# A change to a kernel

A Trainium2 kernel in raw Bass. Each change is traced through the code before it is run; then its result is given, and at the end why.

## The inputs

From the reference program:

~~~python
D_MODEL = 2048
BATCH = 1
SEQ = 256
DEPTH = 1
PLE_DIM = 256
EPS = 1e-6
GM_CHUNK = 128
GM_GROUP_DIM = 128
GM_GROUPS = D_MODEL // 256
GM_WIDTH = GM_GROUPS * GM_GROUP_DIM
DN_HEAD_DIM = 128
DN_HEADS = D_MODEL // DN_HEAD_DIM
DN_WIDTH = DN_HEADS * DN_HEAD_DIM
DN_CONV = 4
DN_CHUNK = 64
D_FF = ((-(-(8 * D_MODEL) // 3) + 255) // 256) * 256
IN_SIZES = (2 * GM_WIDTH, 3 * DN_WIDTH, DN_WIDTH, DN_HEADS, DN_HEADS, 2 * D_MODEL)
IN_WIDTH = sum(IN_SIZES)
IN_SPLIT_POINTS = tuple(int(c) for c in np.cumsum(IN_SIZES)[:-1])
kernel_name = "hybrid_gmlp_gated_deltanet_block"
~~~

The reference program's inputs, by name, type and shape:

~~~text
x: float32 [1, 256, 2048]
p: float32 [1, 1, 256, 256]
norm_mix: float32 [1, 2048]
w_in: float32 [1, 2048, 14368]
gm_v_norm: float32 [1, 1024]
gm_w_s: float32 [1, 8, 128, 128]
gm_b_s: float32 [1, 8, 128]
dn_conv_w: float32 [1, 4, 6144]
dn_a_log: float32 [1, 16]
dn_dt_bias: float32 [1, 16]
dn_out_norm: float32 [1, 128]
w_branch_a: float32 [1, 1024, 2048]
w_branch_b: float32 [1, 2048, 2048]
w_out: float32 [1, 2048, 2048]
norm_ffn: float32 [1, 2048]
w_gate_up: float32 [1, 2048, 11264]
w_down: float32 [1, 5632, 2048]
ple_norm: float32 [1, 2048]
w_ple_gate: float32 [1, 2048, 2048]
w_ple_proj: float32 [1, 256, 2048]
norm_final: float32 [2048]
~~~

## The kernel

This version passes the check below. Parts that the changes do not touch are left out, as marked.

~~~python
import itertools
import numpy as np
import concourse.bass as bass
from concourse import mybir
F32 = mybir.dt.float32
F32R = mybir.dt.float32r
ACT = mybir.ActivationFunctionType
ALU = mybir.AluOpType
ds = bass.ds
P = 128
SEQ = 256
D = 2048
TILES = SEQ // P
KD = D // P
HEADS = 16
GROUP = 4
NGROUPS = HEADS // GROUP
GM = 1024
GMT = GM // P
FF = 5632
KF = FF // P
PLE = 256
COLS = 256
WIDE = 512
HALF_K = 4
WIDE_K = 2
# ... lines 27 to 30 left out
BIG = 1e30
HID = D // P // HALF_K
HGM = GM // P // HALF_K
# ... lines 34 to 39 stand in the diff
BLK_U, BLK_V, BLK_Q, BLK_K, BLK_DV, BLK_Z, BLK_GA, BLK_GB = 0, 2, 4, 8, 12, 16, 20, 24
C_MIX, C_FFN, C_PLE, C_GMV, C_DNO, C_CONV = 0, 16, 32, 48, 56, 57
NCOL = C_CONV + 4 * 48
# ... lines 43 to 50 stand in the diff
    H0[_name], PER[_name], U0[_name] = _h, _per, (tuple(_u), _uses)
    _h += _n * _per
    _u = [_u[0] + _n * _uses[0], _u[1] + _n * _uses[1]]
# ... lines 54 to 56 left out
for _name, _n, _low in (("qkvz", 8 * NGROUPS, 7 * NGROUPS), ("u", 4, 4), ("ffn", 2 * FB, 2 * FB)):
    E0[_name], L0[_name] = _e, _l
    _e, _l = _e + _n, _l + _low
def half_of(phase, i, n):
    return H0[phase] + PER[phase] * i + n
# ... lines 62 to 68 stand in the diff
    cursor = [(nc.sbuf_base + 63) // 64 * 64]
    def at(name, shape, dt, offset=None):
        size = int(np.prod(shape[1:])) * 4
# ... lines 72 to 75 left out
    def sem(name):
        return nc.alloc_semaphore(name)
# ... lines 78 to 80 left out
    xT = at("xT", [P, KD, SEQ], F32)
    ax = at("ax", [P, KD, 2, SEQ], F32R)
    ahi, alo = ax[:, :, 0], ax[:, :, 1]
    region = cursor[0]
    cursor[0] += 2 * KF * SEQ * 4
    def shared(name, shape, dt, kib):
        return at(name, shape, dt, offset=region + int(kib * 1024))
# ... lines 88 to 103 left out
    diag = shared("diag", [P, 8, 32], F32, 73)
    vnew = shared("vnew", [P, 8, P], F32, 74)
    p32 = shared("p32", [P, 8, 32], F32, 78)
# ... lines 107 to 118 stand in the diff
    g1 = shared("g1", [48, SEQ], F32, 71)
    g2 = shared("g2", [48, SEQ], F32, 72)
    mask_m = shared("mask_m", [P, P], F32, 85)
    mask_q = shared("mask_q", [P, P], F32, 85.5)
    bg = shared("bg", [80, SEQ], F32, 86)
    ident = shared("ident", [P, P], F32, 87)
    ya = shared("ya", [P, GMT, 2, SEQ], F32R, 72)
    yahi, yalo = ya[:, :, 0], ya[:, :, 1]
    yb = shared("yb", [P, KD, 2, SEQ], F32R, 40)
    ybhi, yblo = yb[:, :, 0], yb[:, :, 1]
    mx = shared("mx", [P, KD, 2, SEQ], F32R, 0)
    mhi, mlo = mx[:, :, 0], mx[:, :, 1]
# ... lines 131 to 140 stand in the diff
    hv = at("hv", [48, 3], F32)
    tok = at("tok", [P, 5, TILES, HEADS], F32)
    length = at("length", [P, 3, 8], F32)
# ... lines 144 to 152 left out
    sqsum = at("sqsum", [P, 2, SEQ], F32)
# ... lines 154 to 157 left out
    mixed = squares
# ... lines 159 to 162 left out
    acc = [nc.alloc_psum_tensor(f"acc{n}", [P, 2, WIDE], F32) for n in range(2)]
    ps = [nc.alloc_psum_tensor(f"ps{n}", [P, 2, WIDE], F32) for n in range(2)]
    psf = [x[:].rearrange("p a n -> p (a n)") for x in ps]
    def heads(flat, width):
        return flat.rearrange("p (h n) -> p h n", n=width)
    accv = [a[:].rearrange("p m (q n) -> p m q n", q=2) for a in acc]
    spare = [x[:].rearrange("p m (q n) -> p m q n", q=2) for x in ps]
    psv = [heads(x, SEQ) for x in psf]
    psq = [heads(x, P) for x in psf]
    raw_in = [sem(f"raw_in{n}") for n in range(RING)]
    hi_done, lo_done, half_used = sem("hi_done"), sem("lo_done"), sem("half_used")
    acc_read = [sem(f"acc_read{n}") for n in range(2)]
    cols_in, x_in, ba_in, gm_in, gm_bias_in = (sem("cols_in"), [sem(f"x_in{n}") for n in range(5)], sem("ba_in"), sem("gm_in"),
                                                sem("gm_bias_in"))
    x_again = sem("x_again")
    pool_step, waits_carried = sem("pool_step"), sem("waits_carried")
    consts_made, wba_split = sem("consts_made"), sem("wba_split")
    sq_added, sq_summed, mean_inv, r_done = sem("sq_added"), sem("sq_summed"), sem("mean_inv"), sem("r_done")
# ... lines 181 to 184 left out
    low_taken, part_summed, pw_low = sem("low_taken"), sem("part_summed"), sem("pw_low")
    pre_done, conv_mac, conv_done, conv_silu = sem("pre_done"), sem("conv_mac"), sem("conv_done"), sem("conv_silu")
# ... lines 187 to 199 left out
    o_squared, o_scaled, diagT_in, eye_made, diag_turned = sem("o_squared"), sem("o_scaled"), sem("diagT_in"), sem("eye_made"), sem("diag_turned")
    gm_masked, v_gelu, v_mean, v_root, v_normed = sem("gm_masked"), sem("v_gelu"), sem("v_mean"), sem("v_root"), sem("v_normed")
    u_scaled, u_gelu, sv_out, sv_biased, ya_dve, ya_hi, ya_lo = (sem("u_scaled"), sem("u_gelu"), sem("sv_out"), sem("sv_biased"),
# ... lines 203 to 216 stand in the diff
    OUT_DVE, OUT_ACT, OUT_POOL, OUT_LAST = slice(0, 704), slice(704, 1536), slice(1536, 1792), slice(1792, D)
    def out_rows(m, part):
        return out_d[m * P:(m + 1) * P, part]
    def load_half(sp, src, row, h, n):
        if not (isinstance(h, int) and h < RING):
            sp.wait_ge(lo_done, h - RING + 1)
        sp.dma_start(raw[:, n % RING], src[ds(row, P), :].rearrange("p (k n) -> p k n", k=HALF_K)).then_inc(raw_in[n % RING], 16)
    def split_hi(act, phase, i, n):
# ... lines 225 to 227 left out
        act.wait_ge(raw_in[s], i * (16 * PER[phase] // RING) + 16 * (H0[phase] // RING + (n + LEAD) // RING + 1))
        if not (isinstance(h, int) and h < RING):
            act.wait_ge(half_used, h - RING + 1)
        nc.scalar.activation(whi[:, s], raw[:, s], ACT.Copy).then_inc(hi_done, 1)
    def split_lo(dve, phase, i, n):
# ... lines 233 to 236 left out
        nc.vector.tensor_tensor(wlo[:, s], raw[:, s], whi[:, s].bitcast(F32), ALU.subtract).then_inc(lo_done, 1)
# ... lines 238 to 245 left out
    def use_half(pe, phase, i, n, buf, first, last, h, x, rows=False, into=acc, low_first=False):
        s = n % RING
        if rows:
            pe.wait_ge(hi_done, half_of(phase, i, n) + 1)
# ... lines 250 to 254 left out
            pe.wait_ge(lo_done, half_of(phase, i, n) + 1)
# ... lines 256 to 259 left out
        else:
            def high(begin, end):
                pe.wait_ge(hi_done, half_of(phase, i, n) + 1)
# ... lines 263 to 307 left out
    def acc_free(pe, phase, i, buf, n):
        u = use_of(phase, i, buf, n)
        if not (isinstance(u, int) and u == 0):
            pe.wait_ge(acc_read[buf], u)
    def acc_full(eng, phase, i, end):
        eng.wait_ge(half_used, half_of(phase, i, end))
# ... lines 314 to 321 left out
    def carry_wait(eng):
        eng.sem_inc(waits_carried, 1)
    def bc(ap, n):
        return ap.unsqueeze(2).to_broadcast([ap.shape[0], ap.shape[1], n])
    def over(r, n):
        return r.unsqueeze(1).to_broadcast([r.shape[0], n, r.shape[1]])
    def piece(ap, j):
        return ap[:, 2 * j:2 * j + 2]
    def tiles(ap, blk):
        return ap[:, ds(2 * blk, 2)]
    X_PARTS = (slice(0, 2), slice(2, 4), slice(4, 8), slice(8, 12), slice(12, 16))
    with nc.Block() as block:
        @block.sync
        def _(sp):
            for c, part in enumerate(X_PARTS):
                sp.dma_start(xT[:, part], xT_d[:, part]).then_inc(x_in[c], 16)
                if c < RING:
                    load_half(sp, win, (BLK_V * HWIDE + c) * P, c, c)
            sp.dma_start(wba_sb[:], wba).then_inc(ba_in, 16)
            sp.dma_start(hv[32:48, 0:2], hv_d).then_inc(ba_in, 16)
# ... lines 342 to 346 left out
            with sp.Fori(0, NGROUPS) as g:
                w_in_block("qkvz", g, BLK_K + g, 0)
                w_in_block("qkvz", g, BLK_Q + g, HWIDE)
                w_in_block("qkvz", g, BLK_DV + g, 2 * HWIDE)
                w_in_block("qkvz", g, BLK_Z + g, 3 * HWIDE)
            w_in_block("u", 0, BLK_U, 0)
            w_in_block("u", 0, BLK_U + 1, HWIDE)
            with sp.Fori(0, MB) as i:
                for w, row, halves, n0 in ((win, BLK_GA * HWIDE, HWIDE, 0), (win, BLK_GB * HWIDE, HWIDE, HWIDE),
# ... lines 356 to 364 stand in the diff
                        for n in range(HID):
# ... lines 366 to 373 stand in the diff
                load_half(sp, wpg, n * P, half_of("ple", 0, n), n)
            for m in range(TILES):
                sp.wait_ge(out_dve, 2 * m + 1)
                sp.dma_start(out_rows(m, OUT_DVE), xtok[:, m, OUT_DVE]).then_inc(stored, 16)
                sp.wait_ge(out_dve, 2 * m + 2)
                sp.wait_ge(out_pool, m + 1)
                last = slice(OUT_POOL.start, OUT_LAST.stop)
                sp.dma_start(out_rows(m, last), xtok[:, m, last]).then_inc(stored, 16)
            sp.wait_ge(stored, 16 * 3 * TILES)
        @block.gpsimd
        def _(pool):
            g = nc.gpsimd
            def chain(ins, value):
                ins.then_inc(pool_step, 1)
                pool.wait_ge(pool_step, value)
            g.memset(ones[:], 1.0).then_inc(consts_made, 1)
            chain(g.memset(ident[:], 0.0), 1)
            g.affine_select(out=ident[:], in_=ident[:], compare_op=ALU.not_equal, fill=1.0, base=0,
                            pattern=[[-1, P]], channel_multiplier=1).then_inc(consts_made, 1)
            chain(g.memset(mask_m[:], 0.0), 2)
            g.affine_select(out=mask_m[:], in_=mask_m[:], compare_op=ALU.is_gt, fill=BIG, base=0,
                            pattern=[[-1, P]], channel_multiplier=1).then_inc(consts_made, 1)
            chain(g.memset(mask_q[:], 0.0), 3)
            g.affine_select(out=mask_q[:], in_=mask_q[:], compare_op=ALU.is_ge, fill=-BIG, base=0,
                            pattern=[[1, P]], channel_multiplier=-1).then_inc(consts_made, 1)
# ... lines 399 to 409 left out
            for q in range(8):
                pool.wait_ge(x0_sq, q + 1)
                g.tensor_tensor(sqsum[:], sqsum[:], piece(t[1], q % 2), ALU.add).then_inc(sq_added, 1)
# ... lines 413 to 434 left out
            def keep_k(n):
                pool.wait_ge(conv_silu, n)
                carry_wait(pool)
                g.tensor_copy(kend[:], conv[1][:, :, P:SEQ]).then_inc(k_kept, 1)
            keep_k(1)
            v0 = 4
# ... lines 441 to 445 left out
                pool.wait_ge(delta_out, 5 * d + 3)
                keep_k(2 * d + 3)
                square_o(d)
# ... lines 449 to 454 stand in the diff
            pool.dma_start(praw, pT_d).then_inc(p_in, 16)
            square_o(NGROUPS - 1)
            pool.wait_ge(delta_out, 5 * NGROUPS - 1)
            pool.dma_start(gmb[:].rearrange("p g n -> p (g n)"), gmb_d.to_broadcast([P, GM])).then_inc(gm_bias_in, 16)
            pool.wait_ge(gm_in, 16)
# ... lines 460 to 480 stand in the diff
                    pool.wait_ge(ff_silu, 2 * i + j + 1)
                    g.tensor_tensor(piece(t[1], j), piece(t[0], j), over(R[:], 2), ALU.mult).then_inc(ff_gate, 1)
# ... lines 483 to 491 stand in the diff
                    pool.wait_ge(ple_sq, 2 * u + m + 1)
                    x = xtok[:, m, c:c + w]
# ... lines 494 to 500 left out
        def _(pe):
            mm = nc.tensor.matmul
            def gemm(phase, i, n0, halves, buf, use, x, rows=False, after=None, h0=0):
                acc_free(pe, phase, i, buf, use)
                for n in range(halves):
                    use_half(pe, phase, i, n0 + n, buf, n == 0, n == halves - 1, h0 + n, x, rows)
                    if after and n in after:
                        after[n]()
            def gemm_pairs(phase, i, n0, halves, buf, use, x):
                acc_free(pe, phase, i, buf, use)
                for n in range(0, halves - 1, 2):
                    use_pair(pe, phase, i, n0 + n, buf, n == 0, n + 2 == halves, n, x, low_now())
                if halves % 2:
                    use_half(pe, phase, i, n0 + halves - 1, buf, False, True, halves - 1, x, low_first=low_now())
# ... lines 515 to 524 left out
            def r_columns():
                pe.wait_ge(r_done, 1)
# ... lines 527 to 676 left out
            def group(g, d):
                for p in range(8):
                    after = {n: (lambda fs: lambda: [f() for f in fs])(fs) for n, fs in stages(d, g, p * HID, HID).items()}
# ... lines 680 to 683 left out
            gemm("v", 0, 0, HWIDE, 0, 0, ax, rows=True,
                 after={0: x_part(1), 1: x_part(2), 3: x_part(3), 5: x_part(4)})
# ... lines 686 to 689 left out
            def spatial():
                pe.wait_ge(v_normed, TILES)
                pe.wait_ge(gm_masked, 1)
                pe.wait_ge(delta_act, 3 * NGROUPS)
                for x in (4, 5, 6, 7, 0, 1, 2, 3):
                    if x == 0:
                        pe.wait_ge(ps_free, NGROUPS + 1)
# ... lines 697 to 699 left out
            def last_steps(n0, width):
                return {n: (lambda fs: lambda: [f() for f in fs])(fs) for n, fs in stages(NGROUPS - 1, None, n0, width).items()}
            for p in range(4):
                gemm("u", 0, p * HID, HID, p % 2, p // 2, ax, after=last_steps(p * HID, HID))
            def operand_ready(done, last):
                return lambda: pe.wait_ge(done, last)
            def turn_mix(blk):
# ... lines 707 to 713 stand in the diff
                gemm("mix", i, HWIDE, HWIDE, 1, 0, ax, rows=True)
                if ready_a:
                    pe.wait_ge(ya_lo, 1)
                gemm("mix", i, 2 * HWIDE, HGMW, 0, 1, ya, rows=True, after=ready_a)
                if ready_b:
                    pe.wait_ge(yb_lo, 1)
# ... lines 720 to 757 stand in the diff
                    k = k0 + kt
                    xh, xl = ax[:, k, 0, m * P:(m + 1) * P], ax[:, k, 1, m * P:(m + 1) * P]
                    o = acc[buf][:, m, 0:COLS]
                    mm(o, xh, whi[:, s, kt], start=begin and kt == 0, stop=False, skip_group_check=True)
# ... lines 762 to 780 stand in the diff
                    acc_free(pe, "proj", 0, n, 0)
                    use_half(pe, "proj", 0, n, n, True, True, 0, px, rows=True)
# ... lines 783 to 792 stand in the diff
            acc_free(pe, "ple", 0, 1, 1)
            for n in range(HID):
                pe.wait_ge(lo_done, half_of("ple", 0, n0 + n) + 1)
# ... lines 796 to 800 left out
            for m in range(TILES):
                for n in range(HID):
                    pe.wait_ge(lo_done, half_of("ple", 0, n0 + n) + 1)
# ... lines 804 to 806 left out
        def _(act):
            f = nc.scalar.activation
            def split(phase, i, a, b):
                for n in range(a, b):
                    split_hi(act, phase, i, n)
            def root(n):
                act.wait_ge(mean_inv, 2 * n + 2)
                f(R[:], Rt[:], ACT.Sqrt).then_inc(r_done, 1)
            def low_part(phase, i, end, buf, dst):
                acc_full(act, phase, i, end)
                f(dst, accv[buf][:, :, 1], ACT.Copy).then_inc(low_taken, 1)
            def pre_part(p, g):
                if not (isinstance(g, int) and g == 0 and p < 2):
                    act.wait_ge(conv_done, 12 * g + 4 * (p // 2 - 1) + 2 * (p % 2 + 1))
                low_part("qkvz", g, (p + 1) * HID, p % 2, piece(pre, p % 2)[:, :, 4:])
            def z_part(g):
# ... lines 823 to 826 left out
                f(zt[:, 0], acc[0][:, 0], ACT.Copy).then_inc(low_taken, 1)
# ... lines 828 to 832 left out
            def silu_z(g):
                act.wait_ge(part_summed, 8 * g + 8)
                carry_wait(act)
                for m in range(TILES):
                    f(zt[:, m], zt[:, m], ACT.Silu, scale=rcol[:, m:m + 1]).then_inc(z_silu, 1)
            def norm_o(d):
                act.wait_ge(o_turned, d + 1)
                f(oT[:, ds(GROUP * d, GROUP)], psv[0], ACT.Copy, scale=cols[:, C_DNO:C_DNO + 1]).then_inc(ps_free, 1)
# ... lines 841 to 892 left out
            def copy_p32(d):
# ... lines 894 to 897 left out
                for a in range(2):
                    part = slice(32 * a, 32 * a + 32)
# ... lines 900 to 1028 left out
            def yb_high(d):
# ... lines 1030 to 1032 left out
                f(ybhi[:, 4 * d:4 * d + 4], oT[:, 4 * d:4 * d + 4], ACT.Copy).then_inc(yb_hi, 1)
            def u_part(b):
                act.wait_ge(q_meaned, NGROUPS)
                act.wait_ge(gram_q_out, NGROUPS)
                low_part("u", 0, (b + 1) * HID, b % 2, piece(t[0], b % 2))
            def ya_high(j):
                act.wait_ge(ya_dve, j + 1)
                f(yahi[:, 4 * j:4 * j + 4], ytmp[:, 4 * j:4 * j + 4], ACT.Copy).then_inc(ya_hi, 1)
            for n in range(PER["u"]):
# ... lines 1042 to 1052 left out
                if n == 9:
                    act.wait_ge(p_in, 16)
                    f(phi, praw, ACT.Copy).then_inc(p_hi, 1)
            def mix_high(blk):
                act.wait_ge(mix_turned, blk + 1)
                f(mhi[:, ds(4 * blk, 4)], psv[0], ACT.Copy).then_inc(mix_hi, 1)
            YS = {0: (lambda: yb_high(1),), 3: (lambda: norm_o(NGROUPS - 1),), 5: (lambda: yb_high(2),), 10: (lambda: ya_high(0),),
                  12: (lambda: ya_high(1),), 14: (lambda: yb_high(3),)}
            def mix(i, extra):
# ... lines 1062 to 1066 left out
                for j in range(2):
# ... lines 1068 to 1071 left out
                    for m in range(TILES):
                        f(sig[j][:, m], acc[j][:, m], ACT.Sigmoid, scale=rcol[:, m:m + 1]).then_inc(gate_sig, 1)
                    act.wait_ge(gate_sig, 4 * i + 2 * j + 2)
                    act.sem_inc(acc_read[j], 1)
                split_mix(2 * HWIDE, MIX)
            o_rt(NGROUPS - 1)
            u_part(3)
            u_block(3)
# ... lines 1080 to 1106 stand in the diff
                        root(1)
                    act.wait_ge(ff_scaled, 2 * i + b + 1)
                    f(piece(t[0], b), piece(t[0], b), ACT.Silu).then_inc(ff_silu, 1)
                    split("ffn", i, n + HID + (2 if first and b == 0 else 0), n + 2 * HID)
                    low_part("ffn", i, n + 2 * HID, 1, piece(t[2], b))
                    act.wait_ge(ff_prod, 2 * i + b + 1)
                    f(tiles(fhi, 2 * i + b), piece(t[2], b), ACT.Copy).then_inc(ff_hi, 1)
# ... lines 1114 to 1134 stand in the diff
                act.wait_ge(ple_sig, 2 * u + 2)
                act.sem_inc(acc_read[u % 2], 1)
            def ple_square(u, m):
                c, w = UNITS[u]
                act.wait_ge(ple_x, 2 * u + m + 1)
                if u:
                    act.wait_ge(ple_sq, 2 * u + m - 1)
                f(squares[:, m, 0:w], xtok[:, m, c:c + w], ACT.Square, accum_out=xsum[:, m, u:u + 1]).then_inc(ple_sq, 1)
# ... lines 1143 to 1152 stand in the diff
                    for m in range(TILES):
                        ple_square((10, 18, 26, 30).index(n), m)
            for m in range(TILES):
# ... lines 1156 to 1163 left out
                f(xtok[:, m, OUT_ACT], xtok[:, m, OUT_ACT], ACT.Copy, scale=xroot[:, m:m + 1]).then_inc(out_act, 1)
# ... lines 1165 to 1167 left out
                act.dma_start(out_rows(m, OUT_ACT), xtok[:, m, OUT_ACT]).then_inc(stored, 16)
        @block.vector
        def _(dve):
            v = nc.vector
            def split(phase, i, a, b):
                for n in range(a, b):
                    split_lo(dve, phase, i, n)
            def mean(n):
                dve.wait_ge(sq_summed, n + 1)
                v.tensor_scalar(Rt[:], psf[0][:, 0:SEQ], 1.0 / D, EPS, ALU.mult, ALU.add).then_inc(mean_inv, 1)
                dve.wait_ge(mean_inv, 2 * n + 1)
                v.reciprocal(Rt[:], Rt[:]).then_inc(mean_inv, 1)
            def x_lo(c):
                dve.wait_ge(x_in[c], 16)
                for k in range(X_PARTS[c].start, X_PARTS[c].stop):
                    dve.wait_ge(x0_hi, k + 1)
                    ins = v.scalar_tensor_tensor(alo[:, k], xT[:, k], cols[:, C_MIX + k:C_MIX + k + 1], ahi[:, k].bitcast(F32),
# ... lines 1185 to 1190 left out
            def sum_parts(phase, n, buf, dst):
                dve.wait_ge(low_taken, L0[phase] + n + 1)
                v.tensor_tensor(dst, accv[buf][:, :, 0], dst, ALU.add).then_inc(part_summed, 1)
                dve.wait_ge(part_summed, E0[phase] + n + 1)
                dve.sem_inc(acc_read[buf], 1)
# ... lines 1196 to 1212 left out
            def convolve(c, p, g, pair):
# ... lines 1214 to 1216 left out
                for tap in range(4):
                    for n in range(2):
# ... lines 1219 to 1224 left out
                        else:
                            dve.wait_ge(conv_mac, 36 * g + 12 * p + 6 * pair + 2 * (tap - 1) + n + 1)
                            ins = v.scalar_tensor_tensor(y, src, w, y, ALU.mult, ALU.add)
# ... lines 1228 to 1428 left out
            def sv_bias():
                dve.wait_ge(sv_out, 1)
                dve.wait_ge(gm_bias_in, 16)
                for x in range(GMT):
                    ins = v.scalar_tensor_tensor(ytmp[:, x].rearrange("p (m t) -> p m t", m=TILES),
# ... lines 1434 to 1439 left out
            def ya_mult(j):
                if j == 0:
                    dve.wait_ge(sv_biased, 1)
                dve.wait_ge(u_gelu, 2 * j + 2)
                v.tensor_tensor(ytmp[:, 4 * j:4 * j + 4], ytmp[:, 4 * j:4 * j + 4], uT[:, 4 * j:4 * j + 4], ALU.mult).then_inc(ya_dve, 1)
            def ya_low(j):
                dve.wait_ge(ya_hi, j + 1)
                v.tensor_tensor(yalo[:, 4 * j:4 * j + 4], ytmp[:, 4 * j:4 * j + 4], yahi[:, 4 * j:4 * j + 4].bitcast(F32), ALU.subtract).then_inc(ya_lo, 1)
            for n in range(PER["u"]):
# ... lines 1449 to 1456 left out
                if n == 10:
                    dve.wait_ge(p_hi, 1)
                    v.tensor_tensor(plo, praw, phi.bitcast(F32), ALU.subtract).then_inc(p_lo, 1)
# ... lines 1460 to 1463 left out
            def take_lo(hi, lo, src, blk, done, signal):
                dve.wait_ge(done, blk + 1)
                v.tensor_tensor(tiles(lo, blk), src, tiles(hi, blk).bitcast(F32), ALU.subtract).then_inc(signal, 1)
            def mix_low(blk):
                dve.wait_ge(mix_hi, blk + 1)
                four = ds(4 * blk, 4)
                v.tensor_tensor(mlo[:, four], psv[0], mhi[:, four].bitcast(F32), ALU.subtract).then_inc(mix_lo, 1)
                dve.wait_ge(mix_lo, blk + 1)
                dve.sem_inc(ps_free, 1)
            def mix(i, extra):
# ... lines 1474 to 1478 left out
                for j, end in ((0, 2 * HWIDE + HGMW), (1, MIX)):
                    split_mix(0 if j == 0 else 2 * HWIDE + HGMW, end)
                    acc_full(dve, "mix", i, end)
                    dve.wait_ge(gate_sig, 4 * i + 2 * j + 2)
                    v.tensor_tensor(sig[j], acc[j][:], sig[j], ALU.mult).then_inc(mix_prod, 1)
                    dve.wait_ge(mix_prod, 3 * i + j + 1)
                    dve.sem_inc(acc_read[j], 1)
                v.tensor_tensor(mixed, sig[0], sig[1], ALU.add).then_inc(mix_prod, 1)
# ... lines 1487 to 1520 stand in the diff
                        mean(1)
                        dve.wait_ge(r_done, 2)
                    v.tensor_tensor(gate, gate, over(R[:], 2), ALU.mult).then_inc(ff_scaled, 1)
                    split("ffn", i, n + HID + (2 if first and b == 0 else 0), n + 2 * HID)
                    sum_parts("ffn", 2 * q + 1, 1, up)
                    dve.wait_ge(ff_gate, q + 1)
                    v.tensor_tensor(up, up, piece(t[1], b), ALU.mult).then_inc(ff_prod, 1)
                    take_lo(fhi, flo, up, q, ff_hi, ff_lo)
# ... lines 1529 to 1535 stand in the diff
                v.tensor_copy(pw[:, 1, WIDE * n:WIDE * (n + 1)], (ps if n > 1 else acc)[n % 2][:, 1]).then_inc(pw_done, 1)
                if n < 2:
                    dve.wait_ge(pw_done, n + 1)
                    dve.wait_ge(pw_low, n + 1)
                    dve.sem_inc(acc_read[n], 1)
            def ple_mean():
                dve.wait_ge(sq_summed, 3)
                v.tensor_scalar(xmean[:], psf[0][:, 0:TILES], 1.0 / D, EPS, ALU.mult, ALU.add).then_inc(mean_inv, 1)
                dve.wait_ge(mean_inv, 5)
                v.reciprocal(xmean[:], xmean[:]).then_inc(mean_inv, 1)
            def ple_add(u, m):
                c, w = UNITS[u]
                y, x = sig[u % 2][:, m, 0:w], xtok[:, m, c:c + w]
# ... lines 1549 to 1559 stand in the diff
                        ple_add((9, 17, 25, 29).index(n), m)
            dve.wait_ge(ple_sq, 2 * len(UNITS) - 2)
            for u in range(3):
                v.tensor_tensor(xpart[:], xpart[:] if u else xsum[:, :, 0], xsum[:, :, u + 1], ALU.add).then_inc(fin_part, 1)
                dve.wait_ge(fin_part, u + 1)
            v.tensor_scalar(xpart[:], xpart[:], 1.0 / D, EPS, ALU.mult, ALU.add).then_inc(fin_part, 1)
            dve.wait_ge(fin_part, 4)
            for m in range(TILES):
                ple_add(4, m)
                dve.wait_ge(ple_sq, 2 * len(UNITS) - 2 + m + 1)
                v.scalar_tensor_tensor(xmean[:, m:m + 1], xsum[:, m, 4:5], 1.0 / D, xpart[:, m:m + 1], ALU.mult, ALU.add).then_inc(fin_inv, 1)
# ... lines 1571 to 1574 left out
                v.tensor_scalar(xtok[:, m, OUT_DVE], xtok[:, m, OUT_DVE], xroot[:, m:m + 1], None, ALU.mult).then_inc(out_dve, 1)
                v.scalar_tensor_tensor(xtok[:, m, OUT_LAST], xtok[:, m, OUT_LAST], xroot[:, m:m + 1], gfin[:, OUT_LAST], ALU.mult,
                                       ALU.mult).then_inc(out_dve, 1)
def halves(w):
    k, n = w.shape
    x = w.reshape(k // (HALF_K * P), HALF_K, P, n // COLS, COLS).transpose(3, 0, 2, 1, 4)
    return np.ascontiguousarray(x.reshape(-1, HALF_K * COLS))
def wide_halves(w):
    k, n = w.shape
    x = w.reshape(k // (WIDE_K * P), WIDE_K, P, n // WIDE, WIDE).transpose(3, 0, 2, 1, 4)
    return np.ascontiguousarray(x.reshape(-1, HALF_K * COLS))
def features(a, n):
    return np.ascontiguousarray(a.reshape(SEQ, n, P).transpose(2, 1, 0))
def kernel(**inputs):
# ... lines 1589 to 1593 left out
    wba = np.zeros((D, 48), np.float32)
    wba[:, 0:16] = w_in[:, ba0:ba0 + HEADS]
    wba[:, 32:48] = w_in[:, ba0 + HEADS:ba0 + 2 * HEADS]
    def per_feature(x):
        return x.reshape(-1, P).T
    conv_w = a["dn_conv_w"][0]
    arrays = {
# ... lines 1601 to 1610 stand in the diff
            + [per_feature(conv_w[t]) for t in range(4)], axis=1)),
        "hv": np.ascontiguousarray(np.stack([a["dn_dt_bias"][0], a["dn_a_log"][0]], axis=1)),
        "gmw": np.ascontiguousarray(a["gm_w_s"][0].transpose(2, 0, 1)),
        "gmb": np.ascontiguousarray(a["gm_b_s"][0].reshape(1, GM)),
        "fin": np.ascontiguousarray(a["norm_final"].reshape(1, D)),
# ... lines 1616 to 1622 left out
~~~

## The check

Each version is built for the chip and then run in the instruction-level simulator with its race detector on. The run must end, and the outputs must be finite and agree with the reference within bounds. A version can fail by a data race, a semaphore race, a deadlock, NaN or inf, wrong values, a read of memory that it has not written, or a refusal by the build. The simulator fills memory that was never written with NaN and refuses most reads of bytes that still belong to an earlier tile.

## Change 1, to the kernel above

~~~diff
--- before.py
+++ after.py
@@ -34,6 +34,7 @@
 HFF = KF // HALF_K
 HWIDE = D // P // WIDE_K
 HGMW = GM // P // WIDE_K
+HFFW = KF // WIDE_K
 GH = 8 * HID
 NB = D // COLS
 FB = FF // COLS
@@ -43,8 +44,8 @@
 MIX = 3 * HWIDE + HGMW
 MB = D // WIDE
 PLAN = [("v", 1, 2 * HWIDE, (1, 1)), ("qkvz", NGROUPS, GH, (4, 4)), ("u", 1, 4 * HID, (2, 2)),
-        ("mix", MB, MIX, (2, 2)), ("out", 2, 4 * HID, (2, 2)), ("ffn", FB // 2, 4 * HID, (2, 2)),
-        ("down", 2, 4 * HFF, (2, 2)), ("proj", 1, 4, (1, 1)), ("ple", 1, 3 * HWIDE + 2 * HID, (3, 2))]
+        ("mix", MB, MIX, (2, 2)), ("out", 1, MB * HWIDE, (2, 2)), ("ffn", FB // 2, 4 * HID, (2, 2)),
+        ("down", 1, MB * HFFW, (2, 2)), ("proj", 1, 4, (1, 1)), ("ple", 1, 3 * HWIDE + 2 * HID, (3, 2))]
 H0, PER, U0 = {}, {}, {}
 _h, _u = 0, [0, 0]
 for _name, _n, _per, _uses in PLAN:
@@ -62,7 +63,7 @@
 def use_of(phase, i, buf, n):
     base, per = U0[phase]
     return base[buf] + per[buf] * i + n
-def build(nc, win, wba, wa, wb, wo, wgu, wd, wpg, wpp, xT_d, pT_d, cols_d, hv_d, gmw_d, gmb_d, fin_d, out_d):
+def build(nc, win, wba, wa, wb, wo, wgu, wd, wpg, wpp, xT_d, xk_d, pT_d, cols_d, hv_d, gmw_d, gmb_d, fin_d, out_d):
     scratch_m = nc.dram_tensor("inv_in", (8, 4, 32, 32), F32, kind="Internal").ap()
     scratch_g = nc.dram_tensor("gate_rows", (HEADS, SEQ), F32, kind="Internal").ap()
     scratch_x = nc.dram_tensor("inv_out", (8, 4, 8, 4, 32), F32, kind="Internal").ap()
@@ -107,12 +108,12 @@
     p64 = shared("p64", [64, 8, 64], F32, 79)
     state = shared("state", [P, GROUP, P], F32, 83)
     vg = xT[:].rearrange("p k n -> p (k n)")[:, 0:TILES * GM].rearrange("p (m n) -> p m n", m=TILES)
+    xtok = xT[:].rearrange("p k n -> p (k n)").rearrange("p (m n) -> p m n", m=TILES)
     zt = xT[:].rearrange("p k n -> p (k n)")[:, TILES * GM:TILES * (GM + WIDE)].rearrange("p (m n) -> p m n", m=TILES)
     uT = shared("uT", [P, GMT, SEQ], F32, 28)
     gb = shared("gb", [P, GROUP, SEQ], F32, 28)
     gmw = shared("gmw", [P, GMT, P], F32, 24)
     gmb = shared("gmb", [P, GMT, P], F32, 36)
-    eye_m = shared("eye_m", [P, P], F32, 36)
     ytmp = shared("ytmp", [P, GMT, SEQ], F32, 16)
     wba_sb = shared("wba_sb", [P, KD, 48], F32, 62)
     wsp = shared("wsp", [P, KD, 112], F32R, 74)
@@ -131,10 +132,9 @@
     fx = shared("fx", [P, KF, 2, SEQ], F32R, 0)
     fhi, flo = fx[:, :, 0], fx[:, :, 1]
     pw = shared("pw", [P, TILES, D], F32, 0)
-    xtok = shared("xtok", [P, TILES, D], F32, 16)
     gfin = shared("gfin", [P, D], F32, 32)
-    eye = shared("eye", [P, P], F32, 40)
     cols = at("cols", [P, NCOL], F32)
+    eye = cols[:, C_CONV:C_CONV + P]
     ones = at("ones", [P, P], F32)
     R = at("R", [P, SEQ], F32)
     Rt = at("Rt", [P, SEQ], F32)
@@ -203,14 +203,13 @@
                                                                sem("ya_dve"), sem("ya_hi"), sem("ya_lo"))
     z_silu, yb_hi, yb_lo = sem("z_silu"), sem("yb_hi"), sem("yb_lo")
     gate_sig, mix_prod, mix_turned, mix_hi, mix_lo = sem("gate_sig"), sem("mix_prod"), sem("mix_turned"), sem("mix_hi"), sem("mix_lo")
-    eye_mix = sem("eye_mix")
-    res = [{k: sem(f"{k}{n}") for k in ("xh", "x", "sq", "gain", "added", "hi", "lo")} for n in range(2)]
+    res = [{k: sem(f"{k}{n}") for k in ("x", "turned", "sq", "added", "hi", "lo")} for n in range(2)]
     ff_scaled, ff_silu, ff_gate, ff_prod, ff_hi, ff_lo = (sem("ff_scaled"), sem("ff_silu"), sem("ff_gate"), sem("ff_prod"),
                                                         sem("ff_hi"), sem("ff_lo"))
     p_in, p_hi, p_lo, pw_done = sem("p_in"), sem("p_hi"), sem("p_lo"), sem("pw_done")
     ple_tile, ple_sig, ple_prod, ple_x, ple_sq, ple_gain = (sem("ple_tile"), sem("ple_sig"), sem("ple_prod"), sem("ple_x"),
                                                           sem("ple_sq"), sem("ple_gain"))
-    eye_again, fin_in, x_turned, x_copied = sem("eye_again"), sem("fin_in"), sem("x_turned"), sem("x_copied")
+    eye_again, fin_in = sem("eye_again"), sem("fin_in")
     fin_part, fin_inv, fin_root = sem("fin_part"), sem("fin_inv"), sem("fin_root")
     out_dve, out_act, out_pool, stored = sem("out_dve"), sem("out_act"), sem("out_pool"), sem("stored")
     UNITS = ((0, WIDE), (WIDE, WIDE), (2 * WIDE, WIDE), (3 * WIDE, COLS), (3 * WIDE + COLS, COLS))
@@ -356,9 +355,9 @@
                                            (wa, 0, HGMW, 2 * HWIDE), (wb, 0, HWIDE, 2 * HWIDE + HGMW)):
                     for n in range(halves):
                         load_half(sp, w, (row + i * halves + n) * P, half_of("mix", i, n0 + n), n0 + n)
-            with sp.Fori(0, 2) as i:
-                for n in range(4 * HID):
-                    load_half(sp, wo, (i * (4 * HID) + n) * P, half_of("out", i, n), n)
+            with sp.Fori(0, MB) as b:
+                for n in range(HWIDE):
+                    load_half(sp, wo, (b * HWIDE + n) * P, H0["out"] + b * HWIDE + n, n)
             with sp.Fori(0, FB // 2) as i:
                 for b in range(2):
                     for up in range(2):
@@ -366,8 +365,8 @@
                             m = (2 * b + up) * HID + n
                             load_half(sp, wgu, ((2 * i + b + up * FB) * HID + n) * P, half_of("ffn", i, m), m)
             with sp.Fori(0, 2) as i:
-                for n in range(4 * HFF):
-                    load_half(sp, wd, (i * (4 * HFF) + n) * P, half_of("down", i, n), n)
+                for n in range(2 * HFFW):
+                    load_half(sp, wd, (i * (2 * HFFW) + n) * P, H0["down"] + i * (2 * HFFW) + n, n)
             for n in range(PER["proj"]):
                 load_half(sp, wpp, n * P, half_of("proj", 0, n), n)
             for n in range(PER["ple"]):
@@ -449,6 +448,10 @@
             v0 += (NGROUPS - 1) * INV_STEPS
             invert(NGROUPS - 1, v0)
             v0 += INV_STEPS
+            pool.wait_ge(conv_done, 12 * NGROUPS)
+            chain(g.memset(eye, 0.0), v0 + 1)
+            g.affine_select(out=eye, in_=eye, compare_op=ALU.not_equal, fill=1.0, base=0,
+                            pattern=[[-1, P]], channel_multiplier=1).then_inc(eye_again, 1)
             pool.wait_ge(vT_out, NGROUPS)
             pool.dma_start(gmw[:], gmw_d).then_inc(gm_in, 16)
             pool.wait_ge(k_scaled, NGROUPS)
@@ -460,21 +463,17 @@
             g.affine_select(out=gmw[:], in_=gmw[:], compare_op=ALU.is_ge, fill=0.0, base=0,
                             pattern=[[0, GMT], [1, P]], channel_multiplier=-1).then_inc(gm_masked, 1)
             pool.wait_ge(sv_out, 1)
-            pool.dma_start(xT[:], xT_d).then_inc(x_again, 16)
-            pool.wait_ge(sv_biased, 1)
-            chain(g.memset(eye_m[:], 0.0), v0 + 1)
-            g.affine_select(out=eye_m[:], in_=eye_m[:], compare_op=ALU.not_equal, fill=1.0, base=0,
-                            pattern=[[-1, P]], channel_multiplier=1).then_inc(eye_mix, 1)
+            pool.dma_start(xtok, xk_d).then_inc(x_again, 16)
             def residual(n):
                 s = res[n]
                 pool.wait_ge(sq_summed, n + 1)
                 g.memset(sqsum[:], 0.0).then_inc(s["added"], 1)
                 pool.wait_ge(s["added"], 1)
-                with pool.Fori(0, 2) as i:
-                    for q in range(4):
-                        pool.wait_ge(s["sq"], 4 * i + q + 1)
-                        g.tensor_tensor(sqsum[:], sqsum[:], piece(t[1], q % 2), ALU.add).then_inc(s["added"], 1)
-                        pool.wait_ge(s["added"], 4 * i + q + 2)
+                for q in range(MB):
+                    pool.wait_ge(s["sq"], q + 1)
+                    for a in range(2):
+                        g.tensor_tensor(sqsum[:], sqsum[:], piece(t[1], a), ALU.add).then_inc(s["added"], 1)
+                        pool.wait_ge(s["added"], 2 * q + a + 2)
             residual(0)
             with pool.Fori(0, FB // 2) as i:
                 for j in range(2):
@@ -483,9 +482,6 @@
             residual(1)
             pool.wait_ge(half_used, H0["proj"])
             pool.dma_start(gfin[:], fin_d.to_broadcast([P, D])).then_inc(fin_in, 16)
-            chain(g.memset(eye[:], 0.0), v0 + 2)
-            g.affine_select(out=eye[:], in_=eye[:], compare_op=ALU.not_equal, fill=1.0, base=0,
-                            pattern=[[-1, P]], channel_multiplier=1).then_inc(eye_again, 1)
             pool.wait_ge(fin_in, 16)
             for u, (c, w) in enumerate(UNITS[:-1]):
                 for m in range(TILES):
@@ -707,7 +703,7 @@
                 pe.wait_ge(mix_prod, 3 * blk + 3)
                 pe.wait_ge(ps_free, NGROUPS + 1 + blk)
                 for x in range(8):
-                    last = nc.tensor.transpose(psq[0][:, x], mixed[:, x % 2, x // 2 * P:(x // 2 + 1) * P], eye_m[:])
+                    last = nc.tensor.transpose(psq[0][:, x], mixed[:, x % 2, x // 2 * P:(x // 2 + 1) * P], eye)
                 last.then_inc(mix_turned, 1)
             def mix(i, gate={}, ready_a={}, ready_b={}):
                 gemm("mix", i, 0, HWIDE, 0, 0, ax, rows=True, after=gate)
@@ -720,38 +716,29 @@
                 gemm("mix", i, 2 * HWIDE + HGMW, HWIDE, 1, 1, yb, rows=True, after=ready_b)
             mix(0, {2: lambda: turn_o(NGROUPS - 1), 4: spatial}, {1: operand_ready(ya_lo, 2)},
                 {2 * d - 1: operand_ready(yb_lo, d + 1) for d in range(1, NGROUPS)})
-            pe.wait_ge(eye_mix, 1)
+            pe.wait_ge(eye_again, 1)
             with pe.Fori(1, MB) as i:
                 mix(i, {1: lambda: turn_mix(i - 1)})
+            def turn_x(n, q):
+                pe.wait_ge(res[n]["x"], q + 1)
+                if q >= 2:
+                    pe.wait_ge(res[n]["sq"], q - 1)
+                for x in range(8):
+                    last = nc.tensor.transpose(psq[q % 2][:, x], xtok[:, x % 2, (4 * q + x // 2) * P:(4 * q + x // 2 + 1) * P], eye)
+                last.then_inc(res[n]["turned"], 1)
             pe.wait_ge(mix_lo, MB - 1)
-            first = {1: lambda: turn_mix(MB - 1), 2: operand_ready(mix_lo, MB)}
-            for b in range(4):
-                gemm("out", 0, b * HID, HID, b % 2, b // 2, mx, after=first if b == 0 else None)
-            with pe.Fori(1, 2) as i:
-                for b in range(4):
-                    gemm_pairs("out", i, b * HID, HID, b % 2, b // 2, mx)
+            for b in range(MB):
+                after = {1: lambda: turn_x(0, b - 1)} if b else {1: lambda: turn_mix(MB - 1), 2 * MB - 3: operand_ready(mix_lo, MB)}
+                gemm("out", 0, b * HWIDE, HWIDE, b % 2, b // 2, mx, rows=True, after=after)
             def ffn_sum():
                 pe.wait_ge(res[0]["added"], 9)
                 sum_squares(1)
             def ple_sum():
                 pe.wait_ge(res[1]["added"], 9)
-                pe.wait_ge(pw_low, 4)
-                pe.wait_ge(pw_done, 4)
                 for m in range(TILES):
                     for k in range(2):
                         last = mm(psf[0][:, m:m + 1], sqsum[:, k, m * P:(m + 1) * P], ones[:, 0:1], start=(k == 0), stop=(k == 1))
                 last.then_inc(sq_summed, 1)
-            def turn_x(part):
-                pe.wait_ge(res[1]["x"], 4 * part + 4)
-                if part == 0:
-                    pe.wait_ge(mean_inv, 5)
-                    pe.wait_ge(eye_again, 1)
-                else:
-                    pe.wait_ge(x_copied, 2)
-                for m in range(TILES):
-                    for k in range(8):
-                        last = nc.tensor.transpose(psq[m][:, k], xT[:, 8 * part + k, m * P:(m + 1) * P], eye[:])
-                last.then_inc(x_turned, 1)
             def narrow(n, k0, buf, m, begin, end):
                 s = n % RING
                 for kt in range(HALF_K):
@@ -762,19 +749,18 @@
                     mm(o, xh, wlo[:, s, kt], start=False, stop=False, skip_group_check=True)
                     last = mm(o, xl, whi[:, s, kt], start=False, stop=end and kt == HALF_K - 1, skip_group_check=True)
                 return last
-            pe.wait_ge(res[0]["lo"], 6)
-            first = {0: {2: operand_ready(res[0]["lo"], 8)}, 1: {0: ffn_sum}}
+            pe.wait_ge(res[0]["lo"], 12)
+            first = {0: {0: lambda: turn_x(0, 3), 2: operand_ready(res[0]["lo"], KD)}, 1: {0: ffn_sum}}
             for b in range(4):
                 gemm("ffn", 0, b * HID, HID, b % 2, b // 2, ax, after=first.get(b))
             with pe.Fori(1, FB // 2) as i:
                 for b in range(4):
                     gemm_pairs("ffn", i, b * HID, HID, b % 2, b // 2, ax)
             pe.wait_ge(ff_lo, FB - 2)
-            for b in range(4):
-                gemm("down", 0, b * HFF, HFF, b % 2, b // 2, fx, after={HFF - 2: operand_ready(ff_lo, FB)} if b == 0 else None)
-            with pe.Fori(1, 2) as i:
-                for b in range(4):
-                    gemm_pairs("down", i, b * HFF, HFF, b % 2, b // 2, fx)
+            pe.wait_ge(mean_inv, 3)
+            for b in range(MB):
+                after = {1: lambda: turn_x(1, b - 1)} if b else {FB - 3: operand_ready(ff_lo, FB)}
+                gemm("down", 0, b * HFFW, HFFW, b % 2, b // 2, fx, rows=True, after=after)
             pe.wait_ge(p_lo, 1)
             for n in range(PER["proj"]):
                 if n < 2:
@@ -783,10 +769,11 @@
                 else:
                     use_half(pe, "proj", 0, n, n - 2, True, True, 0, px, rows=True, into=ps)
             def turn_last():
-                pe.wait_ge(res[1]["lo"], 8)
-                turn_x(1)
-            pe.wait_ge(res[1]["lo"], 6)
-            first = {0: ple_sum, 2: lambda: turn_x(0), 5: turn_last}
+                pe.wait_ge(pw_low, 4)
+                pe.wait_ge(pw_done, 4)
+                turn_x(1, 3)
+            pe.wait_ge(res[1]["lo"], 12)
+            first = {1: turn_last, 5: lambda: (ple_sum(), pe.wait_ge(res[1]["lo"], KD))}
             for u in range(3):
                 gemm("ple", 0, u * HWIDE, HWIDE, u % 2, u // 2, ax, rows=True, after=first if u == 0 else None)
             n0 = 3 * HWIDE
@@ -1080,27 +1067,33 @@
             mix(0, YS)
             with act.Fori(1, MB) as i:
                 mix(i, {3: (lambda: mix_high(i - 1),)})
-            def residual(n, phase, halves, extra={}):
+            def x_high(n, q, gain):
                 s = res[n]
-                def blocks(i, extra):
-                    for b in range(4):
-                        for h in range(b * halves, (b + 1) * halves):
-                            split(phase, i, h, h + 1)
-                            for stage in extra.get(h, ()):
-                                stage()
-                        act.wait_ge(s["gain"], 4 * i + b + 1)
-                        f(tiles(ahi, 4 * i + b), piece(t[0], b % 2), ACT.Copy).then_inc(s["hi"], 1)
-                        act.wait_ge(s["added"], 1 + 4 * i + (0, 0, 1, 2)[b])
-                        f(piece(t[1], b % 2), tiles(xT, 4 * i + b), ACT.Square).then_inc(s["sq"], 1)
-                if extra:
-                    blocks(0, extra)
-                with act.Fori(1 if extra else 0, 2) as i:
-                    blocks(i, {})
-            residual(0, "out", HID, {2: (lambda: mix_high(MB - 1),)})
+                act.wait_ge(s["turned"], q + 1)
+                for k in range(4 * q, 4 * q + 4):
+                    f(ahi[:, k], psv[q % 2][:, k % 4], ACT.Copy, scale=cols[:, gain + k:gain + k + 1]).then_inc(s["hi"], 1)
+                if q:
+                    act.wait_ge(s["added"], 2 * q + 1)
+                act.wait_ge(s["lo"], 4 * q + 4)
+                f(t[1][:], psv[q % 2], ACT.Square).then_inc(s["sq"], 1)
+            def residual(n, phase, halves, gain, extra={}):
+                for b in range(MB):
+                    for h in range(halves):
+                        split(phase, 0, b * halves + h, b * halves + h + 1)
+                        if b and h == 2:
+                            x_high(n, b - 1, gain)
+                        for stage in extra.get(b * halves + h, ()):
+                            stage()
+            residual(0, "out", HWIDE, C_FFN, {2: (lambda: mix_high(MB - 1),)})
             def ffn(i, first=False):
                 for b in range(2):
                     n = 2 * b * HID
-                    split("ffn", i, n, n + HID)
+                    if first and b == 0:
+                        split("ffn", i, 0, 1)
+                        x_high(0, MB - 1, C_FFN)
+                        split("ffn", i, 1, HID)
+                    else:
+                        split("ffn", i, n, n + HID)
                     low_part("ffn", i, n + HID, 0, piece(t[0], b))
                     if first and b == 0:
                         split("ffn", i, HID, HID + 2)
@@ -1114,21 +1107,19 @@
             ffn(0, first=True)
             with act.Fori(1, FB // 2) as i:
                 ffn(i)
-            residual(1, "down", HFF)
+            residual(1, "down", HFFW, C_PLE)
             for n in range(PER["proj"]):
                 split("proj", 0, n, n + 1)
                 acc_full(act, "proj", 0, n + 1)
                 f(pw[:, 0, WIDE * n:WIDE * (n + 1)], (ps if n > 1 else acc)[n % 2][:, 0], ACT.Copy).then_inc(pw_low, 1)
-            def copy_x(part):
-                act.wait_ge(x_turned, part + 1)
-                for m in range(TILES):
-                    f(xtok[:, m, 8 * P * part:8 * P * (part + 1)], psf[m], ACT.Copy).then_inc(x_copied, 1)
             def ple_sigmoid(u, m):
                 w = UNITS[u][1]
                 if u >= 2:
                     act.wait_ge(ple_x, 2 * u - 3 + m)
                 f(sig[u % 2][:, m, 0:w], acc[u % 2][:, m, 0:w], ACT.Sigmoid, scale=rcol[:, m:m + 1]).then_inc(ple_sig, 1)
             def ple_unit(u):
+                if u == 0:
+                    act.wait_ge(r_done, 3)
                 acc_full(act, "ple", 0, min(HWIDE * (u + 1), 3 * HWIDE + HID))
                 for m in range(TILES):
                     ple_sigmoid(u, m)
@@ -1143,10 +1134,10 @@
             for n in range(PER["ple"]):
                 split_hi(act, "ple", 0, n)
                 if n == 2:
+                    x_high(1, MB - 1, C_PLE)
+                if n == 7:
                     act.wait_ge(mean_inv, 6)
                     f(rcol[:], xmean[:], ACT.Sqrt).then_inc(r_done, 1)
-                if n in (4, 7):
-                    copy_x(n // 7)
                 if n in (8, 16, 24, 28):
                     ple_unit((8, 16, 24, 28).index(n))
                 if n in (10, 18, 26, 30):
@@ -1487,34 +1478,37 @@
             mix(0, YS)
             with dve.Fori(1, MB) as i:
                 mix(i, {3: (lambda: mix_low(i - 1),)})
+            def x_low(n, q, gain):
+                s = res[n]
+                for k in range(4 * q, 4 * q + 4):
+                    dve.wait_ge(s["hi"], 4 * q + 2 * (k % 4 // 2) + 2)
+                    v.scalar_tensor_tensor(alo[:, k], psv[q % 2][:, k % 4], cols[:, gain + k:gain + k + 1], ahi[:, k].bitcast(F32),
+                                           ALU.mult, ALU.subtract).then_inc(s["lo"], 1)
             def residual(n, phase, halves, gain, extra={}):
                 s = res[n]
-                def blocks(i, extra):
-                    for b in range(4):
-                        for h in range(b * halves, (b + 1) * halves):
-                            split(phase, i, h, h + 1)
-                            for stage in extra.get(h, ()):
-                                stage()
-                        acc_full(dve, phase, i, (b + 1) * halves)
-                        q = 4 * i + b
-                        x, part = tiles(xT, q), accv[b % 2]
-                        v.tensor_tensor(x, part[:, :, 0], x, ALU.add).then_inc(s["xh"], 1)
-                        dve.wait_ge(s["xh"], q + 1)
-                        v.tensor_tensor(x, part[:, :, 1], x, ALU.add).then_inc(s["x"], 1)
-                        dve.wait_ge(s["x"], q + 1)
-                        dve.sem_inc(acc_read[b % 2], 1)
-                        v.tensor_tensor(piece(t[0], b % 2), x, bc(cols[:, ds(gain + 2 * q, 2)], SEQ), ALU.mult).then_inc(s["gain"], 1)
-                        take_lo(ahi, alo, piece(t[0], b % 2), q, s["hi"], s["lo"])
-                if extra:
-                    blocks(0, extra)
-                with dve.Fori(1 if extra else 0, 2) as i:
-                    blocks(i, {})
+                for b in range(MB):
+                    for h in range(halves):
+                        split(phase, 0, b * halves + h, b * halves + h + 1)
+                        if b and h == 2:
+                            x_low(n, b - 1, gain)
+                        for stage in extra.get(b * halves + h, ()):
+                            stage()
+                    acc_full(dve, phase, 0, (b + 1) * halves)
+                    x = xtok[:, :, WIDE * b:WIDE * (b + 1)]
+                    v.tensor_tensor(x, acc[b % 2][:], x, ALU.add).then_inc(s["x"], 1)
+                    dve.wait_ge(s["x"], b + 1)
+                    dve.sem_inc(acc_read[b % 2], 1)
             dve.wait_ge(x_again, 16)
-            residual(0, "out", HID, C_FFN, {2: (lambda: mix_low(MB - 1),)})
+            residual(0, "out", HWIDE, C_FFN, {2: (lambda: mix_low(MB - 1),)})
             def ffn(i, first=False):
                 for b in range(2):
                     n, q, gate, up = 2 * b * HID, 2 * i + b, piece(t[0], b), piece(t[2], b)
-                    split("ffn", i, n, n + HID)
+                    if first and b == 0:
+                        split("ffn", i, 0, 1)
+                        x_low(0, MB - 1, C_FFN)
+                        split("ffn", i, 1, HID)
+                    else:
+                        split("ffn", i, n, n + HID)
                     sum_parts("ffn", 2 * q, 0, gate)
                     if first and b == 0:
                         split("ffn", i, HID, HID + 2)
@@ -1529,7 +1523,7 @@
             ffn(0, first=True)
             with dve.Fori(1, FB // 2) as i:
                 ffn(i)
-            residual(1, "down", HFF, C_PLE)
+            residual(1, "down", HFFW, C_PLE)
             for n in range(PER["proj"]):
                 split("proj", 0, n, n + 1)
                 acc_full(dve, "proj", 0, n + 1)
@@ -1549,11 +1543,12 @@
                 dve.wait_ge(ple_sig, 2 * u + m + 1)
                 v.tensor_tensor(y, y, pw[:, m, c:c + w], ALU.mult).then_inc(ple_prod, 1)
                 dve.wait_ge(ple_prod, 2 * u + m + 1)
-                dve.wait_ge(x_copied, 4)
                 v.tensor_tensor(x, x, y, ALU.add).then_inc(ple_x, 1)
             for n in range(PER["ple"]):
                 split_lo(dve, "ple", 0, n)
-                if n == 1:
+                if n == 2:
+                    x_low(1, MB - 1, C_PLE)
+                if n == 6:
                     ple_mean()
                 if n in (9, 17, 25, 29):
                     for m in range(TILES):
@@ -1601,10 +1596,10 @@
         "win": np.concatenate([halves(w_in[:, :GM]), wide_halves(w_in[:, GM:2 * GM]), halves(w_in[:, 2 * GM:ba0 - D]), wide_halves(w_in[:, ba0 - D:ba0]),
                                wide_halves(w_in[:, ba0 + 2 * HEADS:])], axis=0),
         "wba": np.ascontiguousarray(wba.reshape(KD, P, 48).transpose(1, 0, 2)),
-        "wa": wide_halves(a["w_branch_a"][0]), "wb": wide_halves(a["w_branch_b"][0]), "wo": halves(a["w_out"][0]),
-        "wgu": halves(a["w_gate_up"][0]), "wd": halves(a["w_down"][0]), "wpg": np.concatenate([wide_halves(a["w_ple_gate"][0][:, :3 * WIDE]), halves(a["w_ple_gate"][0][:, 3 * WIDE:])], axis=0),
+        "wa": wide_halves(a["w_branch_a"][0]), "wb": wide_halves(a["w_branch_b"][0]), "wo": wide_halves(a["w_out"][0]),
+        "wgu": halves(a["w_gate_up"][0]), "wd": wide_halves(a["w_down"][0]), "wpg": np.concatenate([wide_halves(a["w_ple_gate"][0][:, :3 * WIDE]), halves(a["w_ple_gate"][0][:, 3 * WIDE:])], axis=0),
         "wpp": wide_halves(a["w_ple_proj"][0]),
-        "xT": features(a["x"][0], KD), "pT": features(a["p"][0, 0], PLE // P),
+        "xT": features(a["x"][0], KD), "xk": np.ascontiguousarray(a["x"][0].reshape(TILES, P, D).transpose(1, 0, 2)), "pT": features(a["p"][0, 0], PLE // P),
         "cols": np.ascontiguousarray(np.concatenate([
             per_feature(a["norm_mix"][0]), per_feature(a["norm_ffn"][0]), per_feature(a["ple_norm"][0]),
             per_feature(a["gm_v_norm"][0]), per_feature(a["dn_out_norm"][0])]
~~~

### Trace

1. Diff in order.
 - Constants: `HFFW` = 22. PLAN makes "out" one trip of 32 halves and "down" one trip of 88, uses (2,2) each.
 - Arguments and buffers: adds `xk_d`. `xtok` becomes a token-major view of `xT`; `eye` becomes columns 57..184 of `cols`; `eye_m` and the old `eye` go.
 - Semaphores: `res` now holds x, turned, sq, added, hi, lo. `eye_mix`, `x_turned`, `x_copied` go.
 - SP: new loops for wo and wd.
 - Pool: `eye` is built after the last `invert`; `xtok` loads from `xk_d`; sqsum gets two adds per q.
 - PE: `turn_x(n, q)` into ps[q % 2]; "out" and "down" use rows=True.
 - ACT and DVE: `x_high`, `x_low`, a new `residual`, moved ple steps.
 - Host: wo and wd through `wide_halves`, plus "xk".

2. Counts. MB*HWIDE = 4*8 = 32 equals the old 2*16, and MB*HFFW = 88 equals the old 2*44, so every later `H0` is unchanged. Uses fall from 4 to 2 per buffer. The new DVE residual does one `dve.sem_inc(acc_read[b % 2], 1)` per block, four blocks, two per buffer. These agree.

3. Ring slots. Does restarting n at 0 every 8 halves break `raw[:, n % RING]`? The mix loop restarts every 28 and ffn every 16 under the same formula, so RING divides 4, and so it divides 8 and 44. PE, ACT and DVE use n up to 31 or 87, giving the same slots. The lines defining RING and LEAD are left out.

4. Weights. `wide_halves` orders rows as column block, k half, partition: wo is 4 blocks of 8 halves, row (b*8+n)*P; wd is 4 of 22, and i*44+n runs over b*22+h. Row length is 1024 either way. The rows path already serves mix with this layout and leaves the whole product in `acc[j][:]`. The residual's `acc[b % 2][:]` and `xtok[:, :, 512b:512b+512]` are both [128,2,512], with one PSUM input. Legal.

5. `eye` in `cols`. 57+128 = 185 is below NCOL 249. Are conv weights still needed? ACT's wait pattern gives 12 `conv_done` per group, and Pool waits for 48, so the last convolution is over. C_DNO is column 56, outside. The memset chains at v0+1, the value the removed `eye_m` chain used next. PE waits `eye_again` 1 before mix trip 1, which holds the first `turn_mix`.

6. `xtok` over `xT`. The load keeps its place after `sv_out`, so the vg and zt readers are ordered as for the former reload of the same bytes. "xk" is [p, m, d] with token m*128+p, matching rows output. DVE waits `x_again` 16 before the first add.

7. Transposition. For x, `psq[..][:, x]` takes token tile x % 2 and feature tile 4q + x//2; `psv[..][:, k % 4]` covers psq slots 2(k % 4) and the next, tokens 0..255. Correct.

8. Out phase order on PE. `mix_lo` ≥ 3 covers tiles 0..11, halves 0..5; the stage after half 5 waits for 4. `turn_mix(3)` follows half 1, and `mix_high`/`mix_low` stand after split 2 on ACT and DVE, so no cycle. `turn_x(0,0)` in b=1 overwrites ps[0] after PE waited `mix_lo` 4.

9. Do ACT and DVE meet in a PSUM bank? The Trainium skill's PSUM page says even two reads of one bank and quadrant collide. A bank holds two of the four k slices. DVE waits hi 4q+2 for slices 0 and 1, when ACT has moved to the other bank, and hi 4q+4 for slices 2 and 3. The Square over both banks waits `s["lo"]` 4q+4. Never together.

10. Reuse of ps by turn_x. q=2 waits sq 1 and q=3 waits sq 2; each Square followed its block's lo count, so both readers are finished. `sum_squares(1)` into ps[0] waits added 9, hence sq 4. `turn_x(1,0)` needs `mean(1)` to have read ps[0]: the new `pe.wait_ge(mean_inv, 3)` is exactly that read.

11. proj n=2 writes ps[0], last filled by `turn_x(1,2)`, with no res wait in view. Is it a race? `use_half` with rows waits `hi_done` and `lo_done` of that half. ACT issues that split after Square(1,2), which itself waited for DVE's lo 12. The PSUM page gives ScalarE and VectorE strict FIFO queues, and their increments fire on completion; the passing PE wait on the final `ins` of loops rests on the same property. Thus the wait covers the reads. ps[1] for n=3 held q=1, older still.

12. ple. Halves 0..5 need tiles 0..11, covered by lo 12. After half 1, `turn_last` waits `pw_low` and `pw_done` 4, then writes ps[1]. ACT and DVE run q=3 after split 2. After half 5 PE waits added 9, sums into ps[0] (proj readers done), then waits lo 16. DVE reaches `ple_mean` after split 6, ACT its root after split 7; neither is needed for PE's half 5. `mean_inv` reaches 5 and 6, `r_done` 3.

13. t[1] and sqsum. Pool: memset gives added 1, adds give 2..9; Square q ≥ 1 waits 2q+1, after the adds of q-1. Square 0 lost its wait: for n=1, ACT already waited the last `ff_prod`, after DVE read t[1]; for n=0, it waits `turned`, behind PE's `turn_mix(3)` and, through x and `x_again`, Pool's earlier work. t[1]'s definition is left out; `piece` implies four slices.

14. ax. hi and lo of residual 0 are written after `turned`, behind the mix matmuls in PE order; residual 1 follows all ffn matmuls. q=3 writes tiles 12..15 while PE reads 0..11. ffn waits lo 16 after half 2, which covers half 3.

15. Cyclic waits at q=3 of residual 0: DVE adds block 3 (x = 4), runs `split("ffn", i, 0, 1)`, then `x_low`; PE uses half 0, turns; ACT runs `split("ffn", i, 0, 1)`, then `x_high`. Square waits added 7, from sq 3. It resolves.

16. Removed waits in `ple_add`: `x_copied` stood for xtok and pw. xtok is DVE's own write, waited by `s["x"]`; pw is covered since `ple_sig` follows acc_full, behind PE's `pw_done` and `pw_low` waits. `down` half 19 waits `ff_lo` 22 before tiles 40..43.

17. No fault found. The riskiest new access is proj's write of ps[0] over residual data; the hi and lo waits in `use_half`, behind Square in ACT's queue, close it. The forecast is a pass, with the left-out definitions of t, RING and LEAD as the remaining doubt.

Verdict before the run: it passes the check (chance of passing: 85 in 100).

### Result

The version passed the check. It also gave the right result on a Trainium2 chip.

## Why change 1 passed

A near version failed with a data race:

~~~text
RaceCondition: Single-core race (core 0)
READ(rcol_104) without proper synchronization with prior op WRITE(rcol_104) which is Activation instruction #962, but this READ is only synchronized with Activation instructions through #960.
Prior Instruction I-10257 : ACT Activation wait:S[mean_inv]>=6 out=[dt.float32@rcol_104_set:[[2, 128], [1, 2]]] in=[dt.float32@xmean_107_set:[[2, 128], [1, 2]], 0, 1, 0] func=ActivationFunctionType.Sqrt  update:S[r_done]++1
[cut]
~~~

From that version to this one:

~~~diff
--- before.py
+++ after.py
@@ -1119,4 +1119,6 @@
                 f(sig[u % 2][:, m, 0:w], acc[u % 2][:, m, 0:w], ACT.Sigmoid, scale=rcol[:, m:m + 1]).then_inc(ple_sig, 1)
             def ple_unit(u):
+                if u == 0:
+                    act.wait_ge(r_done, 3)
                 acc_full(act, "ple", 0, min(HWIDE * (u + 1), 3 * HWIDE + HID))
                 for m in range(TILES):
~~~

The delicate place is `rcol`. This change moves `f(rcol[:], xmean[:], ACT.Sqrt).then_inc(r_done, 1)` from `n == 2` to `n == 7`, and `ple_unit(0)` at `n == 8` reads it as `scale=rcol[:, m:m + 1]`. What keeps that right is `if u == 0:` with `act.wait_ge(r_done, 3)`; `root(0)`, `root(1)` and this Sqrt make 3.

The near version lacks only those two lines. Its message names the Sqrt, ACT instruction #962, as the unsynchronized prior write, and says the read is ordered only through #960. The reader is not named; it is likely the first Sigmoid. `acc_full` there waits for PE to use halves 0 to 7, which proves ACT's split of half 7, issued before the Sqrt, and not the Sqrt itself.

In the kernel before the change the Sqrt stood at `n == 2`, ahead of the split of half 7, so the same `acc_full` wait already proved it. A second chain did too: ACT's second `copy_x` waited `x_turned` 2, behind PE's `pe.wait_ge(x_copied, 2)`, behind ACT copies issued after the Sqrt. The change moves the Sqrt past that split and removes that chain.

The rule comes from the message: queue order on ACT does not order a read after a write. The Trainium skill's VectorE page agrees, measuring a stale ScalarE `scale` operand taken from an accumulator output, but says one intervening op removed the staleness in the DVE case. Here a split intervenes, so harm on a chip is unclear, not run.

The trace in hindsight. The forecast was right, but the trace never tested the place that mattered. Step 12 puts ACT's "root after split 7" and records "`r_done` 3" as a value reached, without naming `rcol`, its read one split later on the same queue, or the wait between them. Step 16 lists waits removed from `ple_add` but not the `x_copied`/`x_turned` chain that had also ordered `rcol`. Step 17 names proj's write of ps[0] as riskiest; that was a lesser risk.

Recounted: `mean_inv` 3, added 9 and 7, lo 12 and 16, `ff_lo` 22 all hold.

The pass settles the doubts over RING, LEAD and t in the simulator. Step 3 rested on the left-out RING and LEAD, step 13 on the left-out definition of t.

To carry over. When a change moves a ScalarE write closer to a ScalarE read of it as a `scale` operand, or removes a cross-engine round trip between them, check for a wait or an explicit drain that proves that write complete, such as a wait on its own semaphore count or one that proves a later activation; a wait that proves only an earlier ACT instruction does not cover it.
